# A change to a kernel

A Trainium2 kernel in raw Bass. Each change is traced through the code before it is run; then its result is given, and at the end why.

## The inputs

From the reference program:

~~~python
D_MODEL = 1024
BATCH = 1
SEQ = 1024
DEPTH = 1
DEC_BATCH = 8
DEC_SEQ = 8
PAST_LEN = 8192
PAGE_SIZE = 128
N_META = 16
H_R = 8
HD_R = 64
C_R = H_R * HD_R
D_W_LORA = 64
D_A_LORA = 64
D_G_LORA = 128
P_R = 3 * C_R + D_W_LORA + D_A_LORA + D_G_LORA
LNX_EPS = 64e-5
H_A = 8
H_KV = 4
HD_A = 64
C_A = H_A * HD_A
C_KV = H_KV * HD_A
H_IDX = 8
D_IDX = 64
TOPK_MAX = 256
P_A = C_A + 2 * C_KV + H_IDX * D_IDX + H_IDX + D_IDX
ROPE_THETA = 500000.0
ROT_FRAC = 4
Q_BLOCK = 128
P_G = 2 * D_MODEL
N_IN = P_R + P_A + P_G
D_FF = ((8 * D_MODEL // 3 + 127) // 128) * 128
CONV_W = 3
RMS_EPS = 1e-6
kernel_name = 'hybrid_rwkv7_dsa_step'
~~~

The reference program's inputs, by name, type and shape:

~~~text
x_prompt: float32 [1, 1024, 1024]
x_sample: float32 [8, 8, 1024]
cache_k: float32 [1, 640, 128, 4, 64]
cache_v: float32 [1, 640, 128, 4, 64]
cache_kidx: float32 [1, 640, 128, 64]
state_rwkv: float32 [1, 8, 8, 64, 64]
state_rwkv_shift: float32 [1, 8, 1792]
state_ffn_conv: float32 [1, 8, 2, 2816]
page_table: int32 [8, 64]
meta_tokens: float32 [16, 1024]
norm1_g: float32 [1, 1024]
w_in: float32 [1, 1024, 5448]
rwkv_mu: float32 [1, 1792]
rwkv_w0: float32 [1, 512]
rwkv_w_w2: float32 [1, 64, 512]
rwkv_a0: float32 [1, 512]
rwkv_w_a2: float32 [1, 64, 512]
rwkv_w_g2: float32 [1, 128, 512]
rwkv_k_k: float32 [1, 512]
rwkv_k_a: float32 [1, 512]
rwkv_r_k: float32 [1, 8, 64]
rwkv_lnx_g: float32 [1, 512]
rwkv_lnx_b: float32 [1, 512]
w_br_rwkv: float32 [1, 512, 1024]
w_br_attn: float32 [1, 512, 1024]
w_out: float32 [1, 1024, 1024]
norm2_g: float32 [1, 1024]
w_up: float32 [1, 1024, 5632]
conv_w: float32 [1, 3, 2816]
conv_b: float32 [1, 2816]
w_down: float32 [1, 2816, 1024]
final_norm_g: float32 [1024]
~~~

## The kernel

This version passes the check below. Parts that the changes do not touch are left out, as marked.

~~~python
import concourse.bass as bass
from concourse import mybir
from contextlib import ExitStack
F32 = mybir.dt.float32
I32 = mybir.dt.int32
U32 = mybir.dt.uint32
ALU = mybir.AluOpType
ACT = mybir.ActivationFunctionType
AX = mybir.AxisListType
D = 1024
KD = D // 128
N_META, SEQ = 16, 1024
TP = N_META + SEQ
NSEQ, QS = 8, 8
TS = NSEQ * QS
R = TP + TS
# ... lines 17 to 19 left out
HD = 64
P_R, P_A = 1792, 1608
# ... lines 22 to 27 left out
def norm(nc, ctx, K, tag, x, gain, xT, ident, ahead=()):
    with ExitStack() as sc:
# ... lines 30 to 32 left out
        ss = sc.enter_context(nc.sbuf_tensor(f"{tag}_ss", [128, NB], F32))
# ... lines 34 to 38 left out
        g_in, summed, rooted, scaled, turned, stored = (
            nc.alloc_semaphore(name=f"{tag}_{n}")
            for n in ("g_in", "summed", "rooted", "scaled", "turned", "stored"))
        with nc.Block() as block:
            @block.sync
            def _(sp):
                sp.dma_start(g[:, :], gain.rearrange("(k p) -> p k", p=128),
                             allow_slow_non_contiguous=True).then_inc(g_in, 16)
                for b, (r, n) in enumerate(BLOCKS):
# ... lines 48 to 50 left out
                    if 2 <= b and ahead:
                        dst, src, arrived = ahead[b - 2]
# ... lines 53 to 92 left out
def dsa_project(nc, W, w_loaded, cos, sin, xT, ident, T, k_out, v_out, ki_out, S):
    NC4 = P_A // 4
    with ExitStack() as sc:
# ... lines 96 to 100 left out
        PG = sc.enter_context(nc.psum_tensor("pa_PG", [128, 4, 512], F32))
        PT = sc.enter_context(nc.psum_tensor("pa_PT", [128, 12, 128], F32))
        written = [nc.alloc_semaphore(name=f"pa_written{i}") for i in range(2)]
        cs_in, gemm_done, copied, roped, turned, stored, spilled = (
            nc.alloc_semaphore(name=f"pa_{n}")
# ... lines 106 to 187 left out
CH = 64
COLS = [(0, 368), (368, 368), (736, 368)]
def prompt_and_project(nc, I, T, xT, ya_dram, PM_dram, shift_out, gates, ident):
# ... lines 191 to 194 left out
    with ExitStack() as sc:
        sc.enter_context(nc.cleanup_on_exit())
        def sb(name, shape, dt=F32):
            return sc.enter_context(nc.sbuf_tensor(f"dp_{name}", shape, dt))
# ... lines 199 to 210 left out
        W = sb("W", [128, 2, KD, 256])
# ... lines 212 to 224 left out
        (small_in, later_in, dotted, rectified, weighted, masked, scored, peaked, expd, tiled, untiled, summed,
         normed, placed, zeroed, product, copied, mixed, sent) = (nc.alloc_semaphore(name=f"dp_{n}") for n in names)
        w_in, gate_out, pm_out, ya_out = (
            [nc.alloc_semaphore(name=f"dp_{n}{i}") for i in range(2)] for n in ("w_in", "gate_out", "pm_out", "ya_out"))
# ... lines 229 to 247 left out
        with nc.Block() as block:
# ... lines 249 to 390 left out
            def _(act):
                fill = iter(range(NU))
                def evacuate(u):
# ... lines 394 to 404 left out
                    act.wait_ge(product, u + 1)
# ... lines 406 to 426 left out
                def attention(j):
                    i, n, m = QB[j]
                    tiles = tiles0[j]
                    for h in range(8):
                        u = 8 * j + h
                        act.wait_ge(peaked, u + 1)
                        act.activation(P[0:n, u % 2, 0:m], P[0:n, u % 2, 0:m], ACT.Exp,
                                       bias=npeak[0:n, u % 2:u % 2 + 1], scale=HD ** -0.5,
                                       accum_out=den[0:n, j % 2, h:h + 1])
                        act.drain().then_inc(expd, 1)
                        if u >= 2:
                            act.wait_ge(summed, u - 1)
# ... lines 439 to 461 left out
                act.wait_ge(small_in, 32)
# ... lines 463 to 473 left out
            def _(pool):
# ... lines 475 to 477 left out
                pool.wait_ge(small_in, 32)
# ... lines 479 to 497 left out
            def _(dve):
# ... lines 499 to 536 left out
                def peak_of(j, h):
# ... lines 538 to 540 left out
                    if u >= 2:
                        dve.wait_ge(summed, u - 1)
                    dve.tensor_tensor_reduce(out=P[0:n, u % 2, 0:m], in0=PSC[0:n, 0:m], in1=MASK[0:n, 0:m],
                                             scale=1.0, scalar=-3.4e38, op0=ALU.add, op1=ALU.max,
# ... lines 545 to 549 left out
                def normalise(j):
                    i, n, m = QB[j]
                    dn = den[0:n, j % 2, :]
                    dve.wait_ge(summed, 8 * j + 8)
# ... lines 554 to 561 left out
                    dve.drain().then_inc(normed, 1)
# ... lines 563 to 580 left out
def sample_scores(nc, S, I, SC, ident):
    with ExitStack() as sc:
        sc.enter_context(nc.cleanup_on_exit())
        def sb(name, shape, dt=F32):
            return sc.enter_context(nc.sbuf_tensor(f"ss_{name}", shape, dt))
# ... lines 586 to 598 left out
        PK = sc.enter_context(nc.psum_tensor("ss_PK", [128, 2, 4, 128], F32))
        PS = sc.enter_context(nc.psum_tensor("ss_PS", [128, 2, 512], F32))
        PW = sc.enter_context(nc.psum_tensor("ss_PW", [16, 2, 512], F32))
        small_in, q_in, zeroed, ready, idx_ready, woven, turned, evacuated, dotted, rectified, weighted, \
            placed, sent = (
                nc.alloc_semaphore(name=f"ss_{n}") for n in (
                    "small_in", "q_in", "zeroed", "ready", "idx_ready", "woven", "turned", "evacuated",
                    "dotted", "rectified", "weighted", "placed", "sent"))
        kx_in = [nc.alloc_semaphore(name=f"ss_kx_in{i}") for i in range(2)]
        with nc.Block() as block:
            @block.sync
            def _(sp):
                for dst, src in ((pt[:, :], I["pt_half"]), (half[:, :], I["half"]), (KIT[:, :], S["kiT"]),
                                 (sel[:, :], I["sel16"])):
                    sp.dma_start(dst, src).then_inc(small_in, 16)
                wi = S["wi"].rearrange("(p s q) h -> s h q p", s=2, q=8)
                for s in range(2):
                    for h in range(8):
                        sp.dma_start(wcol[16 * h + 8 * s:16 * h + 8 * s + 8, :], wi[s, h],
                                     allow_slow_non_contiguous=True).then_inc(small_in, 16)
# ... lines 619 to 643 left out
            def _(act):
                def weave(p):
                    for s in range(2):
# ... lines 647 to 649 left out
                        act.activation(KXI[:, :, s, :], KX[:, s, :].rearrange("p (o d) -> p o d", d=HD),
                                       ACT.Copy).then_inc(woven, 1)
# ... lines 652 to 663 left out
            def _(pe):
                pe.wait_ge(q_in, 16 * 16)
                pe.wait_ge(ready, 1)
                for g in range(4 * NCH + 2):
# ... lines 668 to 687 left out
                    if g >= 2:
# ... lines 689 to 693 left out
                        pe.matmul(PW[:, e % 2, 0:w], WB[:, e // NCH, :], RL[:, e % 2, 0:w],
                                  start=True, stop=True).then_inc(weighted, 1)
            @block.vector
            def _(dve):
                dve.wait_ge(small_in, 16 * 20)
                dve.tensor_scalar(idx[:, :], pt[:, :], 2.0, half[:, 0:1], ALU.mult, ALU.add)
# ... lines 700 to 703 left out
                def place(e):
# ... lines 705 to 708 left out
                    if c < 16:
                        dve.tensor_copy(
                            SC16[:, 0:PAST].rearrange("q (l o) -> q o l", o=64)[:, 4 * c:4 * c + 4, :],
                            PW[:, e % 2, :].rearrange("q (o l) -> q o l", o=4)).then_inc(placed, 1)
                    else:
                        dve.tensor_copy(SC16[:, PAST:PAST + QS], PW[:, e % 2, 0:QS]).then_inc(placed, 1)
                for g in range(4 * NCH):
                    p, c = g // NCH, g % NCH
                    if g >= 2:
                        dve.wait_ge(dotted, g - 1)
                    if c < 16:
                        dve.wait_ge(turned, 16 * p + c + 1)
                        dve.tensor_copy(KTC[:, g % 2, :],
                                        PK[:, g % 2].rearrange("p o l -> p (o l)")).then_inc(evacuated, 1)
                    else:
                        for s in range(2):
                            b = 2 * p + s
                            last = dve.tensor_copy(KTC[64 * s:64 * s + 64, g % 2, 0:QS],
                                                   KIT[64 * s:64 * s + 64, 8 * b:8 * b + 8])
                        last.then_inc(evacuated, 1)
                    if g >= 3:
                        place(g - 3)
# ... lines 731 to 897 stand in the diff
        def sb(name, shape, dt=F32):
            return sc.enter_context(nc.sbuf_tensor(f"rc_{name}", shape, dt))
        XP = sb("XP", [128, 5, 4, CH])
        masks = sb("masks", [128, 18, CH])
        RM, MV, RN, BK = (sb(n, [128, 3, 4, 128]) for n in ("RM", "MV", "RN", "BK"))
        Z2 = sb("Z2", [128, 3, 4, CH])
        ZT2, Q2 = (sb(n, [128, 2, 4, CH]) for n in ("ZT2", "Q2"))
        W1, WT, U = (sb(n, [128, 4, CH]) for n in ("W1", "WT", "U"))
        ST = sb("ST", [128, 4, CH])
        SS = sb("SS", [128, 4, NSEQ, CH])
        big, big2 = (sb(n, [128, NSEQ, CH]) for n in ("big", "big2"))
        seqm = sb("seqm", [128, NSEQ])
        lng = sb("lng", [128, 4])
        pairs = sb("pairs", [128, 128])
        hsum = sb("hsum", [128, 4, 8])
        hback = sb("hback", [8, 4, 128])
        var = sb("var", [8, 3, 368])
        SQ = sb("SQ", [128, 2, 368])
        YN = sb("YN", [128, 2, 368])
        A0, A1, B0, B1, G0, G1, C0, C1 = (
            sc.enter_context(nc.psum_tensor(f"rc_P{i}", [128, 512], F32)) for i in range(8))
        AA, BB, GG = (A0, A1), (B0, B1), (G0, G1)
        names = ("small_in", "started", "padded", "gram", "g_dve", "g_act", "w1_done", "w1_read", "wt_read", "u_done",
                 "u_read", "y_done", "y_read", "s_done", "s_read", "spread", "sent", "ss_in", "mean_done", "centred",
                 "squared", "var_done", "var_read", "deviated", "rooted", "back_done", "gated", "yr_ready")
        (small_in, started, padded, gram, g_dve, g_act, w1_done, w1_read, wt_read, u_done, u_read, y_done, y_read,
         s_done, s_read, spread, sent, ss_in, mean_done, centred, squared, var_done, var_read, deviated, rooted, back_done,
         gated, yr_ready) = (nc.alloc_semaphore(name=f"rc_{n}") for n in names)
        z_ready, q_done, q_read, t_done, t_read, z_done = (
            [nc.alloc_semaphore(name=f"rc_{n}{i}") for i in range(2)]
# ... lines 928 to 937 left out
        before = lambda c: sum(levels(x) for x in range(c % 2, c, 2))
# ... lines 939 to 941 left out
        def rows(c, g, i, p):
            if c == SHORT:
                return XP[g, i, p, :]
            src = (PM[g, p], PM[g, 12 + p], F["B"][g, p], PM[g, 4 + p], PM[g, 8 + p])[i]
# ... lines 946 to 951 left out
        with nc.Block() as block:
            @block.sync
            def _(sp):
                for dst, src in ((masks[:, :, :], I["masks"]), (seqm[:, :], I["seqm"]),
                                 (lng[:, :], I["lng"]), (pairs[:, :], I["ones_pair"]),
                                 (hsum[:, :, :], I["hsum"]), (hback[:, :, :], I["hback"])):
                    sp.dma_start(dst, src).then_inc(small_in, 16)
# ... lines 959 to 963 left out
                for j, (c, w) in enumerate(COLS):
                    sp.wait_ge(yr_ready, j + 1)
                    sp.dma_start(yr_dram[:, :, c:c + w], F["G"][:, :, c:c + w]).then_inc(sent, 16)
# ... lines 967 to 978 left out
            def _(pe):
# ... lines 980 to 988 left out
                def gram_b(n):
# ... lines 990 to 993 left out
                    each(G0, of(n, BE), both(n), 128, 0, 128).then_inc(gram, 1)
                def gram_t(n):
# ... lines 996 to 998 left out
                    each(G1, of(n, VV), eye, CH, CH, 128).then_inc(gram, 1)
                def gram_k(n):
                    pe.wait_ge(g_dve, 3 * n + 1)
                    each(G0, of(n, KK), both(n), 128, 0, 128).then_inc(gram, 1)
                def rows_bk(n):
                    pe.wait_ge(g_dve, 3 * n + 2)
                    each(G1, of(n, BE), eye, CH, 0, 128)
                    each(G1, of(n, KK), eye, CH, CH, 128).then_inc(gram, 1)
# ... lines 1007 to 1048 left out
                def chain_u(c):
                    pe.wait_ge(w1_read, c + 1)
                    pe.wait_ge(z_ready[c % 2], readied(c) + levels(c) + 1)
                    each(C0, lambda g, p: Z2[g, c % 3, p, :], lambda g, p: W1[g, p, :]).then_inc(u_done, 1)
# ... lines 1053 to 1094 left out
                def back(j):
                    c, w = COLS[j]
                    pe.wait_ge(rooted, j + 1)
                    for p in range(4):
# ... lines 1099 to 1101 left out
                        pe.matmul((C0, C1, G0, G1)[p][:, 0:w], hback[:, p, :], var[:, j, 0:w],
                                  start=True, stop=True).then_inc(back_done, 1)
                pe.wait_ge(small_in, 16 * 6)
# ... lines 1105 to 1145 left out
                for j, (c, w) in enumerate(COLS):
# ... lines 1147 to 1154 left out
                    for p in range(4):
                        pe.wait_ge(squared, 4 * j + p + 1)
# ... lines 1157 to 1161 left out
            def _(act):
                def copy_t(n, l):
                    s = n % 2
                    act.wait_ge(t_done[s], before(n) + l + 1)
                    act.activation(ZT2[:, s], half(BB[s]), ACT.Copy).then_inc(t_read[s], 1)
                for c in range(-2, NCK):
# ... lines 1168 to 1170 left out
                    if 0 <= c < SAMPLE:
                        act.wait_ge(w1_done, c + 1)
                        act.activation(W1[:, :, :], half(C0), ACT.Copy).then_inc(w1_read, 1)
                    if c == SAMPLE:
                        act.wait_ge(w1_done, c + 1)
                        act.activation(WT[:, :, :], half(C0), ACT.Copy).then_inc(wt_read, 1)
                        act.wait_ge(w1_done, c + 2)
                        act.activation(W1[:, :, :], half(C0), ACT.Copy).then_inc(w1_read, 1)
                    if ahead:
                        copy_t(x, 2)
                    if c >= 0:
                        act.wait_ge(u_done, c + 1)
                        act.activation(U[:, :, :], half(C0), ACT.Copy).then_inc(u_read, 1)
                    if new:
                        copy_t(n, 0)
                    if c >= 0:
                        r, w = row0(c), width(c)
                        act.wait_ge(y_done, c + 1)
                        act.activation(YR[:, :, r:r + w], half(C1)[:, :, 0:w], ACT.Copy).then_inc(y_read, 1)
# ... lines 1190 to 1195 left out
                    if new:
                        act.wait_ge(gram, 4 * n + 4)
                        act.activation(BK[:, n % 3], halves(G1), ACT.Copy).then_inc(g_act, 1)
                for u, (j, p) in enumerate(UNITS):
# ... lines 1200 to 1203 left out
                    act.activation(SQ[:, u % 2, 0:w], YR[:, p, c:c + w], ACT.Square).then_inc(squared, 1)
                    if p == 3:
                        act.wait_ge(var_read, j + 1)
                        act.activation(var[:, j, 0:w], var[:, j, 0:w], ACT.Sqrt).then_inc(deviated, 1)
            @block.vector
            def _(dve):
# ... lines 1210 to 1220 left out
                def gram_t(n):
                    dve.wait_ge(gram, 4 * n + 2)
                    dve.tensor_tensor(MV[:, n % 3], halves(G1), two(kind(n, 2)), ALU.mult).then_inc(g_dve, 1)
                def gram_k(n):
                    dve.wait_ge(gram, 4 * n + 3)
                    dve.tensor_tensor(RN[:, n % 3], halves(G0), two(kind(n, 4)), ALU.mult).then_inc(g_dve, 1)
# ... lines 1227 to 1286 left out
                    dve.scalar_tensor_tensor(z, z, lng[:, p:p + 1], F["RKK"][:, p, c:c + w], ALU.mult, ALU.add)
                    dve.drain()
                    dve.tensor_tensor(F["G"][:, p, c:c + w], z, F["G"][:, p, c:c + w], ALU.mult)
# ... lines 1290 to 1339 left out
def tail(nc, I, S, SC_dram, gates, yr_dram, ya_dram, v_out, conv_out, y, ident):
    W = 368
    PW = TP - 2 * W
    HALF_F = NF // 2
    with ExitStack() as sc:
        sc.enter_context(nc.cleanup_on_exit())
        def sb(name, shape, dt=F32):
            return sc.enter_context(nc.sbuf_tensor(f"tl_{name}", shape, dt))
        Z = sb("Z", [128, 16 * 1024])
# ... lines 1349 to 1352 left out
        VB, IB, keep, key, hit0, hit1 = (slot256(i) for i in range(6))
        K2, PG2, H2a, H2b, ROW2 = (Z[:, 6152 + 128 * i:6280 + 128 * i] for i in range(5))
        YT = Z[:, 8192:11136].rearrange("p (j k n) -> p j k n", j=2, k=4)
        G = Z[:, 11136:12608].rearrange("p (i n) -> p i n", i=4)
# ... lines 1357 to 1366 left out
        SQ = sb("SQ", [128, 2, W])
# ... lines 1368 to 1374 left out
        ones = sb("ones", [128, 128])
# ... lines 1376 to 1395 left out
        R0, R1, R2, PSUM_S, K0, K1, PSS, PY = (
            sc.enter_context(nc.psum_tensor(f"tl_P{i}", [128, 512], F32)) for i in range(8))
# ... lines 1398 to 1404 left out
        (small_in, sc_in, list_in, late_in, yr_in, ya_in, zeroed, branched, merged, projected, x1_done, squared,
# ... lines 1406 to 1408 left out
         g_ready) = (
             nc.alloc_semaphore(name=f"tl_{n}") for n in names)
        freed = [nc.alloc_semaphore(name=f"tl_freed{i}") for i in range(3)]
        wm_in, g_in, xr_in, wu_in, wd_in, kv_in, y_out = (
            [nc.alloc_semaphore(name=f"tl_{n}{i}") for i in range(k)]
# ... lines 1414 to 1427 left out
        with nc.Block() as block:
            @block.sync
            def _(sp):
                def load_wm(i):
# ... lines 1432 to 1438 left out
                    src = I["wb"][:, m] if m < KD else I["wo"][:, m - KD]
# ... lines 1440 to 1510 left out
            def _(pe):
# ... lines 1512 to 1516 left out
                def sums(i):
                    pe.wait_ge(squared, i + 1)
                    t = i % KD
                    if t == 0 and i:
                        pe.wait_ge(rooted, i // KD)
                    pe.matmul(PSUM_S[:, 0:W], ones[:, :], SQ[:, i % 2, :], start=t == 0,
                              stop=t == KD - 1).then_inc(sq_used, 1)
# ... lines 1524 to 1554 left out
                def rows(g):
# ... lines 1556 to 1691 left out
            def _(act):
# ... lines 1693 to 1697 left out
                def root(n):
# ... lines 1699 to 1701 left out
                    act.activation(RS[:, :], PSUM_S[:, 0:W], ACT.Sqrt, bias=eps[:, 0:1],
                                   scale=1.0 / D).then_inc(rooted, 1)
                def rows(g):
# ... lines 1705 to 1755 left out
                def slot(s):
# ... lines 1757 to 1763 left out
                    if s >= 2 and s % 2 == 0 and s < 34:
# ... lines 1765 to 1768 left out
                        act.activation(P[:, h % 2, :], PSS[0:32, 0:NK], ACT.Exp, bias=st[:, h % 2, 1:2],
                                       scale=HD ** -0.5, accum_out=st[:, h % 2, 2:3])
# ... lines 1771 to 1815 left out
            def _(pool):
# ... lines 1817 to 1838 left out
                for n in range(TS):
                    if n >= 16 and n % 4 == 0:
                        pool.wait_ge(summed, n // 4 - 3)
# ... lines 1842 to 1847 left out
            def _(dve):
# ... lines 1849 to 1892 left out
                def scale(n):
                    dve.wait_ge(rooted, n + 1)
                    dve.reciprocal(RS[:, :], RS[:, :])
                    dve.drain()
                    if n and n % 2 == 0:
                        dve.wait_ge(turned, 3 * n)
                    for t in range(KD):
                        dve.scalar_tensor_tensor(XN[:, t, :], X1[:, t, :], gains[:, n % 2, t:t + 1], RS[:, :],
                                                 ALU.mult, ALU.mult).then_inc(xn_done, 1)
# ... lines 1902 to 1968 left out
                def slot(s):
# ... lines 1970 to 1980 left out
                    if s >= 2 and s % 2 == 0 and s < 34:
# ... lines 1982 to 1986 left out
                        dve.drain().then_inc(normed, 1)
                def finish(s):
                    h = (s - 4) // 2
                    r = 4 * h
                    dve.wait_ge(summed, h + 1)
# ... lines 1992 to 1997 left out
                dve.wait_ge(small_in, 32)
# ... lines 1999 to 2049 left out
def program(nc, I, O, stop=99):
    ctx = ExitStack()
    with ctx:
        def sb(name, shape, dt=F32):
            return ctx.enter_context(nc.sbuf_tensor(name, shape, dt))
# ... lines 2055 to 2057 left out
        S = {"qT": scratch("qT", (128, 4, TS)), "qiT": scratch("qiT", (128, 4, TS)),
             "kT": scratch("kT", (128, 2, TS)), "kiT": scratch("kiT", (128, TS)), "wi": scratch("wi", (TS, 8))}
        PM_dram = scratch("PM_dram", (P_R // 128, 128, R))
# ... lines 2061 to 2064 left out
        with ExitStack() as hold:
            def sh(name, shape):
                return hold.enter_context(nc.sbuf_tensor(name, shape, F32))
# ... lines 2068 to 2070 left out
            with ExitStack() as first:
                W = first.enter_context(nc.sbuf_tensor("pa_W", [128, KD, P_A], F32))
                w_loaded = [nc.alloc_semaphore(name=f"pa_w_loaded{k}") for k in range(KD)]
# ... lines 2074 to 2079 left out
        with ExitStack() as hold:
            def sr(name, shape):
                return hold.enter_context(nc.sbuf_tensor(name, shape, F32))
            early = sr("early", [128, 3 * 4 * R])
            F = {n: early[:, 4 * R * i:4 * R * i + 4 * R].rearrange("p (c r) -> p c r", c=4)
                 for i, n in enumerate(("B", "G", "RKK"))}
            PM = sr("PM", [128, 16, R])
            F["A"] = PM[:, 12:16]
            PL = sr("PL", [128, 4, 25])
            with ExitStack() as lowrank:
                PML = lowrank.enter_context(nc.sbuf_tensor("PML", [128, 2, R], F32))
# ... lines 2091 to 2093 left out
def copy(nc, t, o, name):
    with nc.cleanup_on_exit():
        d = nc.alloc_semaphore(name=name)
# ... lines 2097 to 2101 left out
def shape_constants():
    import numpy as np
    f = np.float32
    half = HD // 8
    inv = f(500000.0) ** (-np.arange(half, dtype=f) / half)
    pos = np.concatenate([np.arange(TP), np.tile(PAST + np.arange(QS), NSEQ)]).astype(f)
    angle = pos[:, None] * inv.astype(f)[None, :]
    def by_block(a):
        out = np.zeros((NB * 128, half), f)
        out[:R] = a
        return out.reshape(NB, 128, half).transpose(1, 0, 2)
    p = np.arange(128)
    h, s, q = p // 16, p // 8 % 2, p % 8
    expand = np.zeros((NSEQ, QS, NSEQ, QS, 8), f)
    for b in range(NSEQ):
        for i in range(QS):
            expand[b, i, b, i, :] = 1
    row = p % 64
    S1, T1 = row[:, None], np.arange(CH)[None, :]
    beside = lambda b: (S1 // b % 2 == 0) & (T1 // b == S1 // b + 1)
    seq = S1 // QS == T1 // QS
    upper, lower, upto, full = S1 < T1, S1 > T1, S1 <= T1, S1 >= 0 * T1
    masks = [upto, beside(1), lower, full, upto, upper,
             upto & seq, beside(1), lower & seq, full, upto & seq, upper & seq]
    masks += [beside(2 ** l) for l in range(1, 6)] + [S1 == T1]
    of_pair = (p[:, None] // 64 + 2 * np.arange(4)[None, :])[:, :, None] == np.arange(8)
    keep = np.ones(R, f)
    keep[0:TP:CH] = 0
    keep[TP:R:QS] = 0
    return {
        "cos": by_block(np.cos(angle)), "sin": by_block(np.sin(angle)), "ident": np.eye(128, dtype=f),
        "half": (p % 2).astype(f)[:, None], "sel16": ((s * 8 + q)[:, None] == np.arange(16)).astype(f),
        "late": np.where(np.arange(QS)[None, :] > (p % QS)[:, None], f(LOW), f(0)),
        "expand4": expand.reshape(TS, 16, 32), "ones_all": np.ones((128, 128), f),
        "own": (np.arange(TS)[:, None] // QS == np.arange(NSEQ)).astype(f),
# ... lines 2137 to 2142 stand in the diff
    }
def laid_out(a):
    import numpy as np
    col = lambda v, n: v.reshape(n, 128).T
    pt = a["page_table"]
    tiled = lambda w: w.reshape(-1, 128, w.shape[1]).transpose(1, 0, 2)
    dsa = a["w_in"][0][:, P_R:P_R + P_A]
    q = dsa[:, 0:512].reshape(D, 2, 2, 2, HD).transpose(0, 1, 3, 2, 4).reshape(D, 512)
    dsa = np.concatenate([q, dsa[:, 512:768], dsa[:, 1024:1536], dsa[:, 1544:1608], dsa[:, 768:1024],
                          dsa[:, 1536:1544]], 1)
    tiles = lambda w: w.reshape(-1, 128, w.shape[1] // 128, 128).transpose(1, 2, 0, 3)
    attn = a["w_br_attn"][0].reshape(2, 2, 2, HD, D).transpose(0, 2, 1, 3, 4).reshape(512, D)
    wb = np.stack([tiles(a["w_br_rwkv"][0]), tiles(attn)], 2)
    wu = np.stack([tiles(a["w_up"][0][:, :DFF]), tiles(a["w_up"][0][:, DFF:])], 3)
    x = np.concatenate([a["meta_tokens"], a["x_prompt"][0], a["x_sample"].reshape(TS, D)])
    vecs = [a[n][0].reshape(-1) for n in ("rwkv_w0", "rwkv_a0", "rwkv_k_k", "rwkv_k_a", "rwkv_r_k")]
    return {
        "x": x,
        "norm1_g": a["norm1_g"][0], "gains": np.stack([col(a["norm2_g"][0], 8), col(a["final_norm_g"], 8)], 1),
        "w_rw": np.concatenate([tiled(a["w_in"][0][:, c:c + 256])[:, None] for c in
                                [256 * p for p in range(7)] + [P_R + P_A + 256 * p for p in range(8)]], 1),
        "w_dsa": tiled(dsa), "wb": wb.reshape(128, 8, 1024), "wo": tiles(a["w_out"][0]).reshape(128, 8, 1024),
        "wu": wu.reshape(128, NF, 2048), "wd": tiles(a["w_down"][0]).reshape(128, 8, NF * 128),
        "xt": tiled(x.T),
        "w_w2": a["rwkv_w_w2"][0], "w_a2": a["rwkv_w_a2"][0], "w_g2": a["rwkv_w_g2"][0],
        "cache_kidx": a["cache_kidx"].reshape(NPOOL * 2, PAGE // 2 * HD),
        "cache_kv": np.concatenate([a[n].reshape(NPOOL * PAGE, 256) for n in ("cache_k", "cache_v")], 1),
        "pt_half": pt[:, np.arange(128) // 2].T, "pt_query": np.repeat(pt, QS, 0),
        "mu": col(a["rwkv_mu"][0], 14),
        "shift": a["state_rwkv_shift"][0].reshape(NSEQ, 14, 128).transpose(2, 1, 0),
        "rvec": np.stack([col(v, 4) for v in vecs], 1),
        "lng": col(a["rwkv_lnx_g"][0], 4), "lnb": col(a["rwkv_lnx_b"][0], 4),
        "state": a["state_rwkv"][0].reshape(NSEQ, 4, 2, 64, 64).transpose(2, 4, 1, 0, 3).reshape(128, 4, NSEQ, 64),
        "conv_wb": np.stack([col(a["conv_w"][0, j], NF) for j in range(3)] + [col(a["conv_b"][0], NF)], 1),
        "conv_state": a["state_ffn_conv"][0].reshape(NSEQ, 2, NF, 128).transpose(3, 2, 0, 1),
    }
_OUTS = {"y": (R, D), "k": (R, 256), "v": (R, 256), "ki": (R, 64), "shift": (128, 14, 1 + NSEQ),
         "state_p": (128, 4, 64), "state_s": (128, 4, NSEQ, 64), "conv": (128, NF, 1 + NSEQ, 2)}
def kernel(**inputs):
# ... lines 2182 to 2194 left out
    y, k, v, ki, shift, sp, ss, conv = (np.asarray(got[f"out_{n}"]) for n in _OUTS)
    shift = shift.transpose(2, 1, 0).reshape(1 + NSEQ, P_R)
    sp = sp.reshape(2, 64, 4, 64).transpose(2, 0, 3, 1).reshape(1, 1, 8, 64, 64)
# ... lines 2198 to 2207 left out
~~~

## The check

Each version is built for the chip and then run in the instruction-level simulator with its race detector on. The run must end, and the outputs must be finite and agree with the reference within bounds. A version can fail by a data race, a semaphore race, a deadlock, NaN or inf, wrong values, a read of memory that it has not written, or a refusal by the build. The simulator fills memory that was never written with NaN and refuses most reads of bytes that still belong to an earlier tile.

## Change 1, to the kernel above

~~~diff
--- before.py
+++ after.py
@@ -731,167 +731,197 @@
                 for e in range(4 * NCH - 3, 4 * NCH):
                     place(e)
 def rwkv_factors(nc, I, PM_dram, PM, PML, F, PL):
+    PARTS = [(0, 384), (384, 384), (768, 336)]
+    RESETS = [[(0, 384, CH)], [(384, 768, CH)], [(768, SEQ, CH), (SEQ, TP, TP - SEQ), (TP, R, QS)]]
+    NV = 4 * len(PARTS)
+    RATE = float(2.718281828459045 ** -0.5)
     with ExitStack() as sc:
         sc.enter_context(nc.cleanup_on_exit())
         def sb(name, shape, dt=F32):
             return sc.enter_context(nc.sbuf_tensor(f"rf_{name}", shape, dt))
         vec = sb("vec", [128, 7, 4])
+        minus = sb("minus", [128, 4])
         wa2 = sb("wa2", [128, 512])
         g2 = sb("g2", [128, 512])
         keep = sb("keep", [128, R])
         ones = sb("ones", [128, 128])
-        T1, T2, T3, EE = (sb(f"t{i}", [128, 2, R]) for i in range(4))
-        PA = sc.enter_context(nc.psum_tensor("rf_PA", [128, 3, 512], F32))
-        PB = sc.enter_context(nc.psum_tensor("rf_PB", [128, 3, 512], F32))
-        small_in, squashed, w_done, w_read, a_done, a_read, g_done, g_read, squared, sq_done, rooted, \
-            summed_log, exps, factored, root_done, bonus_done, bonus_read, shifted = (
-                nc.alloc_semaphore(name=f"rf_{n}") for n in (
-                    "small_in", "squashed", "w_done", "w_read", "a_done", "a_read", "g_done", "g_read",
-                    "squared", "sq_done", "rooted", "summed_log", "exps", "factored", "root_done",
-                    "bonus_done", "bonus_read", "shifted"))
-        low_in, k_in, r_in, v_in = (nc.alloc_semaphore(name=f"rf_{n}") for n in ("low_in", "k_in", "r_in", "v_in"))
+        hsum = sb("hsum", [128, 4, 32])
+        hback = sb("hback", [96, 4, 128])
+        inv = sb("inv", [96, 384])
+        SQ, E, T2 = (sb(n, [128, 4, R]) for n in ("SQ", "E", "T2"))
+        W0, W1, A0, A1, G0, G1, PC = (
+            sc.enter_context(nc.psum_tensor(f"rf_P{i}", [128, 512], F32)) for i in range(7))
+        PW, PA, PG = (W0, W1), (A0, A1), (G0, G1)
+        PK, PB = PW, PA
+        names = ("small_in", "low_in", "k_in", "r_in", "v_in", "squashed", "squared", "sq_done", "bounded", "rooted",
+                 "inverted", "w_done", "a_done", "g_done", "back_done", "bonus_done", "w_read", "a_read", "g_read",
+                 "summed", "mapped", "normed", "bonused", "exps", "bonus_read")
+        (small_in, low_in, k_in, r_in, v_in, squashed, squared, sq_done, bounded, rooted, inverted, w_done, a_done,
+         g_done, back_done, bonus_done, w_read, a_read, g_read, summed, mapped, normed, bonused, exps,
+         bonus_read) = (nc.alloc_semaphore(name=f"rf_{n}") for n in names)
+        at = lambda u: (u // 4, u % 4, slice(PARTS[u // 4][0], sum(PARTS[u // 4])), PARTS[u // 4][1])
         with nc.Block() as block:
             @block.sync
             def _(sp):
-                for dst, src in ((vec[:, 0:4, :], I["rvec"][:, 0:4, :]), (vec[:, 5, :], I["rvec"][:, 4, :]),
-                                 (wa2[0:64, :], I["w_w2"]), (wa2[64:128, :], I["w_a2"]), (g2[:, :], I["w_g2"]),
-                                 (keep[:, :], I["keep"]), (ones[:, :], I["ones_pair"]),
-                                 (vec[:, 6, :], I["lnb"])):
+                rows = PM_dram.rearrange("t p n -> p t n")
+                sp.dma_start(PML[:, :, :], rows[:, 12:14]).then_inc(low_in, 16)
+                for dst, src in ((wa2[0:64, :], I["w_w2"]), (wa2[64:128, :], I["w_a2"]),
+                                 (vec[:, 0:4, :], I["rvec"][:, 0:4, :])):
                     sp.dma_start(dst, src).then_inc(small_in, 16)
-                for i in range(2):
-                    sp.dma_start(PML[:, i], PM_dram[12 + i]).then_inc(low_in, 16)
-                for c in range(4):
-                    sp.dma_start(PM[:, 4 + c], PM_dram[4 + c]).then_inc(k_in, 16)
-                    sp.wait_ge(k_in, 16 * c + 16)
-                for c in range(4):
-                    sp.dma_start(PM[:, c], PM_dram[c]).then_inc(r_in, 16)
-                    sp.wait_ge(r_in, 16 * c + 16)
-                for c in range(4):
-                    sp.dma_start(PM[:, 8 + c], PM_dram[8 + c]).then_inc(v_in, 16)
-            def product(pe, out, lhsT, rhs):
-                for j, (c, w) in enumerate(COLS):
-                    last = pe.matmul(out[:, j, 0:w], lhsT, rhs[:, c:c + w], start=True, stop=True)
-                return last
+                sp.dma_start(PM[:, 4:8], rows[:, 4:8]).then_inc(k_in, 16)
+                for dst, src in ((vec[:, 5, :], I["rvec"][:, 4, :]), (vec[:, 6, :], I["lnb"]), (g2[:, :], I["w_g2"]),
+                                 (hsum[:, :, :], I["hsum32"]), (hback[:, :, :], I["hback32"]),
+                                 (keep[:, :], I["keep"]), (ones[:, :], I["ones_pair"])):
+                    sp.dma_start(dst, src).then_inc(small_in, 16)
+                sp.dma_start(PM[:, 0:4], rows[:, 0:4]).then_inc(r_in, 16)
+                sp.dma_start(PM[:, 8:12], rows[:, 8:12]).then_inc(v_in, 16)
             @block.tensor
             def _(pe):
-                pe.wait_ge(small_in, 16 * 8)
+                def bonus(u):
+                    j, c, cols, w = at(u)
+                    pe.wait_ge(bonused, u + 1)
+                    if u >= 2:
+                        pe.wait_ge(bonus_read, u - 1)
+                    pe.matmul(PB[u % 2][:, 0:w], ones[:, :], F["RKK"][:, c, cols], start=True,
+                              stop=True).then_inc(bonus_done, 1)
+                pe.wait_ge(small_in, 16 * 10)
                 pe.wait_ge(squashed, 1)
-                for c in range(4):
-                    ch = slice(128 * c, 128 * c + 128)
-                    if c >= 1:
-                        pe.wait_ge(g_read, c)
-                    product(pe, PA, wa2[0:64, ch], PML[0:64, 0]).then_inc(w_done, 1)
-                    if c >= 1:
-                        pe.wait_ge(rooted, c)
-                    product(pe, PB, wa2[64:128, ch], PML[64:128, 0]).then_inc(a_done, 1)
-                    pe.wait_ge(w_read, c + 1)
-                    product(pe, PA, g2[:, ch], PML[:, 1]).then_inc(g_done, 1)
-                    pe.wait_ge(a_read, c + 1)
-                    pe.wait_ge(squared, c + 1)
-                    product(pe, PB, ones[:, :], T1[:, c % 2]).then_inc(sq_done, 1)
-                for c in range(4):
-                    pe.wait_ge(factored, c + 1)
-                    if c == 0:
-                        pe.wait_ge(g_read, 4)
-                    elif c == 1:
-                        pe.wait_ge(rooted, 4)
-                    else:
-                        pe.wait_ge(bonus_read, c - 1)
-                    product(pe, (PA, PB)[c % 2], ones[:, :], F["RKK"][:, c]).then_inc(bonus_done, 1)
-            def evac(act, out, ps, func, bias=0.0, scale=1.0):
-                for j, (c, w) in enumerate(COLS):
-                    last = act.activation(out[:, c:c + w], ps[:, j, 0:w], func, bias=bias, scale=scale)
-                return last
+                for u in range(NV):
+                    j, c, cols, w = at(u)
+                    if u >= 2:
+                        pe.wait_ge(w_read, u - 1)
+                    pe.matmul(PW[u % 2][:, 0:w], wa2[0:64, 128 * c:128 * c + 128], PML[0:64, 0, cols], start=True,
+                              stop=True).then_inc(w_done, 1)
+                for j, (x, w) in enumerate(PARTS):
+                    for c in range(4):
+                        pe.wait_ge(squared, c + 1)
+                        last = pe.matmul(PC[32 * j:32 * j + 32, 0:w], hsum[:, c, :], SQ[:, c, x:x + w],
+                                         start=c == 0, stop=c == 3)
+                last.then_inc(sq_done, 1)
+                for u in range(NV):
+                    j, c, cols, w = at(u)
+                    if u >= 2:
+                        pe.wait_ge(a_read, u - 1)
+                    pe.matmul(PA[u % 2][:, 0:w], wa2[64:128, 128 * c:128 * c + 128], PML[64:128, 0, cols], start=True,
+                              stop=True).then_inc(a_done, 1)
+                pe.wait_ge(w_read, NV)
+                pe.wait_ge(a_read, NV)
+                pe.wait_ge(inverted, 1)
+                for u in range(NV):
+                    j, c, cols, w = at(u)
+                    if u >= 2:
+                        pe.wait_ge(normed, u - 1)
+                    pe.matmul(PK[u % 2][:, 0:w], hback[32 * j:32 * j + 32, c, :], inv[32 * j:32 * j + 32, 0:w],
+                              start=True, stop=True).then_inc(back_done, 1)
+                    if u >= 2:
+                        pe.wait_ge(g_read, u - 1)
+                    pe.matmul(PG[u % 2][:, 0:w], g2[:, 128 * c:128 * c + 128], PML[:, 1, cols], start=True,
+                              stop=True).then_inc(g_done, 1)
+                    if u >= 2:
+                        bonus(u - 2)
+                bonus(NV - 2)
+                bonus(NV - 1)
             @block.scalar
             def _(act):
-                act.wait_ge(small_in, 16 * 8)
-                act.wait_ge(low_in, 32)
+                def shift(u):
+                    j, c, cols, w = at(u)
+                    act.wait_ge(bonus_read, u + 1)
+                    act.activation(F["RKK"][:, c, cols], F["RKK"][:, c, cols], ACT.Identity, bias=vec[:, 6, c:c + 1])
+                act.wait_ge(low_in, 16)
                 act.activation(PML[0:64, 0, :], PML[0:64, 0, :], ACT.Tanh)
                 act.activation(PML[:, 1, :], PML[:, 1, :], ACT.Sigmoid)
                 act.drain().then_inc(squashed, 1)
-                def maps(c):
-                    act.wait_ge(w_done, c + 1)
-                    if c >= 2:
-                        act.wait_ge(factored, c - 1)
-                    evac(act, EE[:, c % 2], PA, ACT.Sigmoid, bias=vec[:, 0, c:c + 1]).then_inc(w_read, 1)
-                    act.wait_ge(a_done, c + 1)
-                    evac(act, F["B"][:, c], PB, ACT.Sigmoid, bias=vec[:, 1, c:c + 1]).then_inc(a_read, 1)
-                    act.wait_ge(k_in, 16 * c + 16)
-                    act.activation(T1[:, c % 2], PM[:, 4 + c, :], ACT.Square,
-                                   scale=vec[:, 2, c:c + 1]).then_inc(squared, 1)
-                    act.wait_ge(g_done, c + 1)
-                    evac(act, F["G"][:, c], PA, ACT.Copy).then_inc(g_read, 1)
-                maps(0)
+                act.wait_ge(small_in, 16 * 10)
+                for u in range(NV):
+                    j, c, cols, w = at(u)
+                    act.wait_ge(w_done, u + 1)
+                    act.activation(E[:, c, cols], PW[u % 2][:, 0:w], ACT.Sigmoid,
+                                   bias=vec[:, 0, c:c + 1]).then_inc(w_read, 1)
+                act.wait_ge(k_in, 16)
                 for c in range(4):
-                    if c + 1 < 4:
-                        maps(c + 1)
-                    t1, t2, t3, E = (t[:, c % 2] for t in (T1, T2, T3, EE))
-                    act.wait_ge(rooted, c + 1)
-                    act.activation(t1, t1, ACT.Sqrt).then_inc(root_done, 1)
-                    act.wait_ge(summed_log, c + 1)
-                    act.activation(E, t2, ACT.Exp)
-                    act.activation(t2, t2, ACT.Exp, scale=-1.0)
-                    act.activation(t3, t3, ACT.Exp)
+                    act.activation(SQ[:, c], PM[:, 4 + c, :], ACT.Square, scale=vec[:, 2, c:c + 1]).then_inc(squared, 1)
+                for u in range(NV):
+                    j, c, cols, w = at(u)
+                    act.wait_ge(a_done, u + 1)
+                    act.activation(F["B"][:, c, cols], PA[u % 2][:, 0:w], ACT.Sigmoid,
+                                   bias=vec[:, 1, c:c + 1]).then_inc(a_read, 1)
+                act.wait_ge(bounded, 1)
+                act.activation(inv[:, :], inv[:, :], ACT.Sqrt).then_inc(rooted, 1)
+                act.drain()
+                for u in range(NV):
+                    j, c, cols, w = at(u)
+                    act.activation(F["RKK"][:, c, cols], F["B"][:, c, cols], ACT.Identity, bias=vec[:, 4, c:c + 1],
+                                   scale=vec[:, 3, c:c + 1]).then_inc(mapped, 1)
+                    act.wait_ge(summed, u + 1)
+                    act.activation(E[:, c, cols], T2[:, c, cols], ACT.Exp, scale=-RATE)
+                    act.activation(T2[:, c, cols], T2[:, c, cols], ACT.Exp, scale=RATE)
                     act.drain().then_inc(exps, 1)
-                for c in range(4):
-                    act.wait_ge(bonus_read, c + 1)
-                    act.activation(F["RKK"][:, c], F["RKK"][:, c], ACT.Identity,
-                                   bias=vec[:, 6, c:c + 1]).then_inc(shifted, 1)
+                    act.wait_ge(g_done, u + 1)
+                    act.activation(F["G"][:, c, cols], PG[u % 2][:, 0:w], ACT.Copy).then_inc(g_read, 1)
+                    if u >= 4:
+                        shift(u - 4)
+                for u in range(NV - 4, NV):
+                    shift(u)
             @block.vector
             def _(dve):
-                dve.wait_ge(small_in, 16 * 8)
+                def scale(u):
+                    j, c, cols, w = at(u)
+                    A, B, r, k = F["A"][:, c], F["B"][:, c, cols], PM[:, c, cols], PM[:, 4 + c, cols]
+                    dve.wait_ge(exps, u + 1)
+                    for lo, hi, q in RESETS[j]:
+                        a, e = (t[:, lo:hi].rearrange("p (n q) -> p n q", q=q) for t in (A, E[:, c]))
+                        dve.tensor_tensor(a[:, :, 1:q], a[:, :, 1:q], e[:, :, 0:q - 1], ALU.mult)
+                    dve.tensor_tensor(B, B, T2[:, c, cols], ALU.mult)
+                    dve.tensor_tensor(k, k, T2[:, c, cols], ALU.mult)
+                    dve.tensor_tensor(r, r, E[:, c, cols], ALU.mult)
+                def value(u):
+                    j, c, cols, w = at(u)
+                    dve.wait_ge(bonus_done, u + 1)
+                    dve.tensor_tensor(F["RKK"][:, c, cols], PB[u % 2][:, 0:w], PM[:, 8 + c, cols], ALU.mult)
+                    dve.drain().then_inc(bonus_read, 1)
+                dve.wait_ge(small_in, 16 * 10)
                 dve.tensor_scalar(vec[:, 4, :], vec[:, 3, :], -1.0, 1.0, ALU.mult, ALU.add)
+                dve.tensor_scalar(minus[:, :], vec[:, 2, :], -1.0, None, ALU.mult)
                 dve.drain()
-                def sums(c):
-                    t1, t2, t3, E = (t[:, c % 2] for t in (T1, T2, T3, EE))
-                    dve.wait_ge(sq_done, c + 1)
-                    for j, (s, w) in enumerate(COLS):
-                        dve.tensor_scalar(t1[:, s:s + w], PB[:, j, 0:w], 1e-24, None, ALU.max)
-                    dve.drain().then_inc(rooted, 1)
-                    dve.wait_ge(squared, c + 1)
-                    dve.tensor_scalar(F["A"][:, c], PM[:, 4 + c], vec[:, 2, c:c + 1], None, ALU.mult)
-                    dve.wait_ge(w_read, c + 1)
-                    dve.tensor_scalar(E, E, -float(2.718281828459045 ** -0.5), None, ALU.mult)
-                    dve.drain()
-                    dve.tensor_tensor_scan(t2, keep[:, :], E, 0.0, ALU.mult, ALU.add)
-                    dve.drain()
-                    dve.tensor_tensor(t3, t2, E, ALU.subtract)
-                    dve.drain().then_inc(summed_log, 1)
-                sums(0)
-                for c in range(4):
-                    if c + 1 < 4:
-                        sums(c + 1)
-                    r, k, B, A = PM[:, c], PM[:, 4 + c], F["B"][:, c], F["A"][:, c]
-                    t1, t2, t3, E = (t[:, c % 2] for t in (T1, T2, T3, EE))
-                    dve.wait_ge(root_done, c + 1)
-                    dve.wait_ge(r_in, 16 * c + 16)
-                    dve.reciprocal(t1, t1)
-                    dve.wait_ge(a_read, c + 1)
-                    kf = F["RKK"][:, c]
-                    dve.tensor_scalar(kf, B, vec[:, 3, c:c + 1], vec[:, 4, c:c + 1], ALU.mult, ALU.add)
-                    dve.drain()
-                    dve.tensor_tensor(A, A, t1, ALU.mult)
+                for u in range(NV):
+                    j, c, cols, w = at(u)
+                    dve.wait_ge(w_read, u + 1)
+                    dve.tensor_tensor_scan(T2[:, c, cols], keep[:, cols], E[:, c, cols], 0.0, ALU.mult, ALU.add)
+                    dve.drain().then_inc(summed, 1)
+                dve.wait_ge(sq_done, 1)
+                dve.tensor_scalar(inv[:, 0:PARTS[2][1]], PC[0:96, 0:PARTS[2][1]], 1e-24, None, ALU.max)
+                dve.tensor_scalar(inv[0:64, PARTS[2][1]:384], PC[0:64, PARTS[2][1]:384], 1e-24, None, ALU.max)
+                dve.memset(inv[64:96, PARTS[2][1]:384], 1.0)
+                dve.drain().then_inc(bounded, 1)
+                dve.wait_ge(rooted, 1)
+                dve.reciprocal(inv[:, :], inv[:, :])
+                dve.drain().then_inc(inverted, 1)
+                dve.wait_ge(k_in, 16)
+                dve.wait_ge(r_in, 16)
+                for u in range(NV):
+                    j, c, cols, w = at(u)
+                    A, B = F["A"][:, c, cols], F["B"][:, c, cols]
+                    r, k, kf = PM[:, c, cols], PM[:, 4 + c, cols], F["RKK"][:, c, cols]
+                    dve.wait_ge(back_done, u + 1)
+                    dve.scalar_tensor_tensor(A, k, minus[:, c:c + 1], PK[u % 2][:, 0:w], ALU.mult, ALU.mult)
+                    dve.drain().then_inc(normed, 1)
+                    dve.wait_ge(mapped, u + 1)
+                    dve.scalar_tensor_tensor(B, B, -1.0, A, ALU.mult, ALU.mult)
                     dve.tensor_tensor(k, k, kf, ALU.mult)
                     dve.drain()
-                    dve.tensor_tensor(B, B, A, ALU.mult)
                     dve.scalar_tensor_tensor(kf, r, vec[:, 5, c:c + 1], k, ALU.mult, ALU.mult)
-                    dve.drain()
-                    dve.wait_ge(exps, c + 1)
-                    dve.scalar_tensor_tensor(A, A, -1.0, t3, ALU.mult, ALU.mult)
-                    dve.tensor_tensor(B, B, t2, ALU.mult)
-                    dve.tensor_tensor(k, k, t2, ALU.mult)
-                    dve.tensor_tensor(r, r, E, ALU.mult)
-                    dve.tensor_copy(PL[:, c, 0:16], E[:, CH - 1:SEQ:CH])
-                    dve.tensor_copy(PL[:, c, 16:17], E[:, TP - 1:TP])
-                    dve.tensor_copy(PL[:, c, 17:25], E[:, TP + QS - 1:R:QS])
-                    dve.drain().then_inc(factored, 1)
-                dve.wait_ge(v_in, 64)
+                    dve.drain().then_inc(bonused, 1)
+                    scale(u)
+                    if u == 2:
+                        dve.wait_ge(v_in, 16)
+                    if u >= 2:
+                        value(u - 2)
                 for c in range(4):
-                    dve.wait_ge(bonus_done, c + 1)
-                    for j, (s, w) in enumerate(COLS):
-                        last = dve.tensor_tensor(F["RKK"][:, c, s:s + w], (PA, PB)[c % 2][:, j, 0:w],
-                                                 PM[:, 8 + c, s:s + w], ALU.mult)
-                    last.then_inc(bonus_read, 1)
+                    dve.tensor_copy(PL[:, c, 0:16], E[:, c, CH - 1:SEQ:CH])
+                    dve.tensor_copy(PL[:, c, 16:17], E[:, c, TP - 1:TP])
+                    dve.tensor_copy(PL[:, c, 17:25], E[:, c, TP + QS - 1:R:QS])
+                value(NV - 2)
+                value(NV - 1)
 def rwkv_chunks(nc, I, PM, F, PL, s_out, ss_out, yr_dram, ident):
     with ExitStack() as sc:
         sc.enter_context(nc.cleanup_on_exit())
@@ -2137,6 +2167,8 @@
         "masks": np.stack(masks, 1).astype(f),
         "seqm": (row[:, None] // QS == np.arange(NSEQ)).astype(f),
         "ones_pair": (p[:, None] // 64 == p[None, :] // 64).astype(f),
+        "hsum32": np.concatenate([of_pair, np.zeros((128, 4, 24))], 2).astype(f),
+        "hback32": np.tile(np.concatenate([of_pair, np.zeros((128, 4, 24))], 2).transpose(2, 1, 0), (3, 1, 1)).astype(f),
         "hsum": of_pair.astype(f), "hback": of_pair.transpose(2, 1, 0).astype(f),
         "keep": np.tile(keep, (128, 1)),
         "later": (p[None, :] > p[:, None]).astype(f),
~~~

### Trace

1. The hunks, in order.
- `PARTS`, `RESETS`, `NV` = 12 and `RATE` are new. Work is now cut into twelve units `u` (column part j = u // 4, channel tile c = u % 4).
- SBUF: `minus`, `hsum`, `hback`, `inv`, and full-width `SQ`, `E`, `T2` replace `T1`, `T2`, `T3`, `EE`. PSUM: seven one-bank tensors, with `PK` = `PW` and `PB` = `PA`.
- Sync: merged DMAs for `PML` and `PM`; ten `small_in` transfers.
- Tensor: loops for w, squares, a, then back/g/bonus.
- Scalar: sigmoids, squares, one Sqrt, then map/exp/copy/shift.
- Vector: scans, bounding, then the main loop with `scale` and `value`, and `PL` last.
- Constants: `hsum32`, `hback32`.

2. Loads. Three `small_in` transfers precede `k_in` and seven follow it, so 10 × 16 = 160, and every waiter uses `16 * 10`. Each of `low_in`, `k_in`, `r_in`, `v_in` now has one DMA and a wait of 16, the full count. `rows` is p,t,n, so `rows[:, 4:8]` is [128, 4, 1104], the shape of `PM[:, 4:8]`. `F["A"]` is `PM[:, 12:16]` and no load touches it. Does anyone read raw `PML[64:128, 0]` before it lands? PE waits on `squashed`, which Act raises after `low_in`. Closed.

3. Space. Outer: `early` 52992, `PM` 70656, `PL` 400, `PML` 8832, together 132880 bytes. New: 112 + 16 + 2048 + 2048 + 4416 + 512 + 512 + 2048 + 1536 = 13248, and 3 × 17664 = 52992. The total is 199120 against about 208 KiB = 212992. The remainder is 13872 bytes. `ident` at 512 fits; other outer names are not printed. PSUM takes seven of eight banks.

4. w phase. u=0 and 1 take W0 and W1; u=2 waits `w_read` 1; u=11 waits 10, meaning unit 9, the last user of W1. Act writes `E[:, c, cols]`, and the vector scan for u waits `w_read` u+1. The parts start at 0, 384 and 768, all multiples of 64 where `keep` is 0, so an initial 0.0 per part equals one long scan. 1024 and every eighth column from 1040 also reset. The widths sum to 1104.

5. Squares. Act does four Squares into `SQ`, each raising `squared`; PE waits c+1. The outputs are `PC[0:32]`, `PC[32:64]`, `PC[64:96]`, each group starting at c=0. Can one group's start spoil another? The Trainium skill's PSUM page says clearing is per bank × quadrant, and these groups occupy separate quadrants and are also completed one by one. `sq_done` is raised on the last matmul only; matmuls complete in program order by the TensorE page, so all of `PC` is ready. Widths written: 384, 384, 336.

6. Bounding. The first op reads `PC[0:96, 0:336]`, written in all three quadrants. The second reads `PC[0:64, 336:384]`, written by j=0 and 1. The memset covers `inv[64:96, 336:384]`. Nothing unwritten is read. Is a padded row dangerous? `hsum32` columns 8 to 31 are zero, giving 0, then max 1e-24, root 1e-12, reciprocal 1e12, times a zero row of `hback32`: 0, finite. The drain precedes `bounded`, Sqrt's own increment is `rooted`, and the reciprocal is drained before `inverted`.

7. Constants. `of_pair` is (128, 4, 8), padded to (128, 4, 32); transposed it is (32, 4, 128), tiled to (96, 4, 128). Row 32j+h holds head h, matching `inv[32j+h]`. The back matmul has both operands starting at 32j, namely 0, 32 or 64, with K=32: legal row tiles.

8. Can two row tiles write one bank at once? u=3 (tile 0) uses W1 and u=4 (tile 1) uses W0. The last writer of W0, u=2, was consumed, since u=4 waits `normed` 3. At u=8 the wait is `normed` 7, covering u=6. The first reuse of W0/W1 follows `w_read` 12, and bonus use of A0/A1 follows `a_read` 12. Closed.

9. Main loop, u=0. Vector waits `back_done` 1, writes A = k · (−k_k) · inv, drains, raises `normed`. Act has mapped `RKK` = B·vec3 + vec4. Who wrote vec4? Vector, drained well before `bounded`, which Act waited on. B was written by Act itself and a drain stands between. Vector overwrites B only after `mapped` 1. B becomes −B·A = B·kk, k becomes k·kf, a drain, then kf = r·vec5·k, drained before `bonused`. The old signs came from multiplying A by −1 at the end; the result is the same.
`minus` was drained at the start. The k values Act squared are safe, because `back_done` descends from `inverted`, `sq_done` and `squared` 4.

10. `scale`. Act waits `summed` u+1, writes E = exp(−RATE·T2), then T2 = exp(RATE·T2), and drains. Old `t3` was exp of the exclusive sum: 1 at a reset, the previous E elsewhere. `a[:, :, 1:q] *= e[:, :, 0:q-1]` gives that. The last part has (768,1024,64), (1024,1040,16), (1040,1104,8), each dividing exactly. The exponent reaches at most 64 × 0.607 = 38.8, no overflow. r is multiplied only after the drained kf read. `PL` reads an E that no one changes after `exps` 12.

11. Is there a cycle? At u=5 PE needs `normed` 4 (vector u=3), `g_read` 4 (Act u=3), then bonus(3): `bonused` 4 and `bonus_read` 2, from value(1) in vector u=3. Vector u=5 needs `back_done` 6, which PE issues before bonus(3), with vector u=4 needing bonus(2) from PE u=4. Act u=5 needs `g_done` 6, then shift(1) needs `bonus_read` 2. Each dependency points backward or earlier within the trip. First trips: vector u=2 waits `v_in`, then value(0) needs bonus(0), issued at PE u=2 after `g_read` 1. Last: bonus(10) needs `bonus_read` 9, value(8) in vector u=10; bonus(11) needs 10, value(9) in u=11. value(10) and value(11) follow. Act ends with shift(8) to shift(11), needing up to 12. No cycle.

12. `RKK` ownership: Act map, vector kf (after `mapped`), PE read (after `bonused`), vector value (after `bonus_done`), Act shift (after drained `bonus_read`). The G banks alternate under `g_read` u−1 and Act waits `g_done`. PSUM inputs appear at most once per vector instruction. Every hand-over has a wait.

13. Among the waits removed, `factored`, `root_done`, `shifted` and `a_read` on vector vanish with their increments, and the replacements were traced above. The code that turns the constants into `I` entries is left out; the names match the keys.

14. No fault was found. The riskiest new access is the reuse of W0/W1 by the K=32 matmuls from changing row tiles; `pe.wait_ge(w_read, NV)` and `pe.wait_ge(normed, u - 1)` close it. The forecast is a pass, with residual doubt in the omitted input table and outer allocations.

Verdict before the run: it passes the check (chance of passing: 88 in 100).

### Result

The version passed the check. It also gave the right result on a Trainium2 chip.

## Why change 1 passed

A near version failed with a data race:

~~~text
RaceCondition: Single-core race (core 0)
WRITE(early) without proper synchronization with prior op READ(early) which is Activation instruction #628, but this WRITE is only synchronized with Activation instructions through #627.
Prior Instruction I-8271 : ACT Activation out=[dt.float32@early_set+8832:[[13248, 128], [1, 384]]] in=[dt.float32@early_set:[[13248, 128], [1, 384]], dt.float32@rf_vec_set+16:[[28, 128], [1, 1]], dt.float32@rf_vec_set+12:[[28, 128], [1, 1]], 0] func=ActivationFunctionType.Identity  update:S[rf_mapped]++1
[cut]
~~~

From that version to this one:

~~~diff
--- before.py
+++ after.py
@@ -906,6 +906,6 @@
                     dve.scalar_tensor_tensor(A, k, minus[:, c:c + 1], PK[u % 2][:, 0:w], ALU.mult, ALU.mult)
                     dve.drain().then_inc(normed, 1)
+                    dve.wait_ge(mapped, u + 1)
                     dve.scalar_tensor_tensor(B, B, -1.0, A, ALU.mult, ALU.mult)
-                    dve.wait_ge(mapped, u + 1)
                     dve.tensor_tensor(k, k, kf, ALU.mult)
                     dve.drain()
~~~

The easiest place to break is `F["B"]` in the main loop. For each unit the Activation engine reads B to build the map, `act.activation(F["RKK"][:, c, cols], F["B"][:, c, cols], ACT.Identity, ...).then_inc(mapped, 1)`, and the vector engine then overwrites B in place with `dve.scalar_tensor_tensor(B, B, -1.0, A, ALU.mult, ALU.mult)`. `dve.wait_ge(mapped, u + 1)` stands before that write, so the map has finished reading. The same wait covers the later read of `kf`.

The near version put the wait after the B write. It still covered `kf`, but not the overwrite. The message names the read: input `early` at offset 0, output at +8832. Since 2 × 4 × 1104 = 8832, these are `F["B"]` and `F["RKK"]` for c = 0, and 384 columns from column 0 make it u = 0, with `rf_mapped` as its update. The printed part of the message does not name the writer, but the B write is the only instruction that the moved wait crosses.

At u = 0 `back_done` gives no help. It follows `inverted`, which follows `rooted`, and Activation raises `rooted` before the map. That fits a write synchronised only through #627 when #628 is needed. The deciding rule comes from the code and the message: an in-place write must wait for the other engine's last read of those bytes.

The trace in hindsight. The forecast was right. Step 9 decided it with "Vector overwrites B only after `mapped` 1"; step 14 ranked the W0/W1 reuse as riskier and did not single this wait out.

Step 13 is false in part: "`a_read` on vector vanish with their increments". Only the vector wait goes. The increment stays in `bias=vec[:, 1, c:c + 1]).then_inc(a_read, 1)`, twelve of them, and the tensor engine waits on `a_read`. `shifted` had no wait in the old block, only an increment. Step 1 is also loose in putting `PL` last: `value(NV - 2)` and `value(NV - 1)` follow the `PL` copies.

Steps 3 and 13 left the outer allocations and the `I` entries open; the pass settles that both fit and resolve.

To carry over. When a change makes one engine overwrite in place a buffer that another engine reads for a derived map, check that the wait on the map's semaphore stands before the overwrite, not just before the first use of the map's output.
